# A change to a kernel

A Trainium2 kernel in Tile. Each change is traced through the code before it is run; then its result is given, and at the end why.

## The inputs

From the reference program:

~~~python
D_MODEL = 2048
BATCH = 1
SEQ = 256
DEPTH = 1
DEC_BATCH = 1
DEC_SEQ = 256
PAST_LEN = 128
D_MIX = D_MODEL
W_RG = D_MIX // 2
RG_BLOCKS = 4
RG_BS = W_RG // RG_BLOCKS
RG_C = 8.0
CONV_W = 4
CONV_LEFT = 2
GLA_HEADS = 4
GLA_DV = (D_MIX - W_RG) // GLA_HEADS
GLA_DK = GLA_DV // 2
GK_RANK = 16
GATE_NORM = 16.0
CHUNK = 64
D_FF = 4 * D_MODEL
EPS = 1e-6
QK_W = GLA_HEADS * GLA_DK
V_W = GLA_HEADS * GLA_DV
P_IN = 2 * W_RG + 2 * QK_W + 2 * V_W + 2 * GK_RANK
kernel_name = 'hymba_style_rglru_gla_encoder'
_drawn_inputs = setup_inputs
def setup_inputs(seed: int = 0) -> dict:
    key = jax.random.key(seed)
    ks = jax.random.split(key, 32)
    f32 = jnp.float32
    def nrm(k, shape, scale):
        return scale * jax.random.normal(k, shape, f32)
    def gain(k, n):
        return 1.0 + 0.05 * jax.random.normal(k, (DEPTH, n), f32)
    def lam(k):
        u = jax.random.uniform(k, (DEPTH, W_RG), f32, 0.9, 0.999)
        sg = u ** (1.0 / RG_C)
        return jnp.log(sg) - jnp.log1p(-sg)
    return {
        'x_prompt': jax.random.normal(ks[0], (BATCH, SEQ, D_MODEL), f32),
        'x_sample': jax.random.normal(ks[1], (DEC_BATCH, DEC_SEQ, D_MODEL), f32),
        'norm_mix_pre': gain(ks[2], D_MODEL),
        'w_in': nrm(ks[3], (DEPTH, D_MODEL, P_IN), D_MODEL ** -0.5),
        'rg_conv_w': nrm(ks[4], (DEPTH, CONV_W, W_RG), CONV_W ** -0.5),
        'rg_conv_b': nrm(ks[5], (DEPTH, W_RG), 0.02),
        'rg_a_w_fwd': nrm(ks[6], (DEPTH, RG_BLOCKS, RG_BS, RG_BS), RG_BS ** -0.5),
        'rg_a_b_fwd': nrm(ks[7], (DEPTH, W_RG), 0.02),
        'rg_i_w_fwd': nrm(ks[8], (DEPTH, RG_BLOCKS, RG_BS, RG_BS), RG_BS ** -0.5),
        'rg_i_b_fwd': nrm(ks[9], (DEPTH, W_RG), 0.02),
        'rg_lambda_fwd': lam(ks[10]),
        'rg_a_w_bwd': nrm(ks[11], (DEPTH, RG_BLOCKS, RG_BS, RG_BS), RG_BS ** -0.5),
        'rg_a_b_bwd': nrm(ks[12], (DEPTH, W_RG), 0.02),
        'rg_i_w_bwd': nrm(ks[13], (DEPTH, RG_BLOCKS, RG_BS, RG_BS), RG_BS ** -0.5),
        'rg_i_b_bwd': nrm(ks[14], (DEPTH, W_RG), 0.02),
        'rg_lambda_bwd': lam(ks[15]),
        'gla_gk_w_fwd': nrm(ks[16], (DEPTH, GK_RANK, QK_W), GK_RANK ** -0.5),
        'gla_gk_b_fwd': nrm(ks[17], (DEPTH, QK_W), 0.1),
        'gla_gk_w_bwd': nrm(ks[18], (DEPTH, GK_RANK, QK_W), GK_RANK ** -0.5),
        'gla_gk_b_bwd': nrm(ks[19], (DEPTH, QK_W), 0.1),
        'gla_norm': gain(ks[20], GLA_DV),
        'w_out': nrm(ks[21], (DEPTH, D_MIX, D_MODEL), D_MIX ** -0.5),
        'norm_mix_post': gain(ks[22], D_MODEL),
        'norm_ffn_pre': gain(ks[23], D_MODEL),
        'w_up': nrm(ks[24], (DEPTH, D_MODEL, D_FF), D_MODEL ** -0.5),
        'w_down': nrm(ks[25], (DEPTH, D_FF, D_MODEL), D_FF ** -0.5),
        'norm_ffn_post': gain(ks[26], D_MODEL),
    }
def setup_inputs(seed=0):
    import zlib
    import numpy as np
    out = dict(_drawn_inputs(seed))
    spreads = {}
    factors = {'rg_a_b_fwd': 40.523,
     'rg_i_b_fwd': 23.885,
     'rg_a_b_bwd': 42.371,
     'rg_i_b_bwd': 21.993,
     'gla_gk_b_fwd': 3.536,
     'gla_gk_b_bwd': 3.623}
    for name, (base, spread) in spreads.items():
        noise = np.random.default_rng([zlib.crc32(name.encode()), seed]).standard_normal(out[name].shape)
        drawn = base * np.exp(spread * noise) if base else spread * noise
        out[name] = __import__('jax').numpy.asarray(drawn.astype(out[name].dtype))
    for name, factor in factors.items():
        out[name] = (out[name] * factor).astype(out[name].dtype)
    return out
~~~

## The kernel

This version passes the check below.

~~~python
from collections import deque
from contextlib import ExitStack
import concourse.bass as bass
import concourse.tile as tile
from concourse import mybir
from concourse._compat import with_exitstack
from concourse.masks import make_identity
F32 = mybir.dt.float32
F32R = mybir.dt.float32r
I32 = mybir.dt.int32
AF = mybir.ActivationFunctionType
ALU = mybir.AluOpType
PSUM = bass.MemoryType.PSUM
DRAM = bass.MemoryType.DRAM
P = 128
D = 2048
KD = D // P
TOK = 512
SEQ = 256
NT = TOK // P
H = 4
DK = 128
DV = 256
CH = 64
RANK = 16
FF = 4 * D
NG = 8
GF = FF // P // NG
EPS = 1e-6
VC = 352
C_CONVW = 0
C_CONVB = 32
C_AF, C_IF, C_AB, C_IB = 40, 48, 56, 64
C_LAM = 72
C_GKF, C_GKB = 88, 92
C_GN = 96
NVEC = 98
class Item:
    def __init__(self, src, n, mm, pre=None, post=None):
        self.src, self.n, self.mm, self.pre, self.post = src, n, mm, pre, post
@with_exitstack
def hymba_kernel(ctx: ExitStack, tc: tile.TileContext, x, wz, wv, wg, wo, wu, wd, vec, gkw, nw, out):
    nc = tc.nc
    act, dve, pe, pool = nc.scalar, nc.vector, nc.tensor, nc.gpsimd
    const = ctx.enter_context(tc.tile_pool(name="const", bufs=1))
    ring = ctx.enter_context(tc.tile_pool(name="ring", bufs=3))
    actp = ctx.enter_context(tc.tile_pool(name="actp", bufs=1))
    mrp = ctx.enter_context(tc.tile_pool(name="mrp", bufs=1))
    psp = ctx.enter_context(tc.tile_pool(name="psp", bufs=1, space=PSUM))
    drp = ctx.enter_context(tc.tile_pool(name="drp", bufs=1, space=DRAM))
    ctx.enter_context(tc.manual_schedule())
    def bank(i):
        return psp.tile([P, 512], F32, tag=f"b{i}", name=f"b{i}")
    items = []
    raws, splits = {}, {}
    state = {"dma": 0, "split": 0}
    def issue_dma(upto):
        while state["dma"] <= upto and state["dma"] < len(items):
            i = state["dma"]
            r = ring.tile([P, 1024], F32, tag="raw", name="raw")
            nc.sync.dma_start(out=r[:, :items[i].n], in_=items[i].src)
            raws[i] = r
            state["dma"] += 1
    def issue_split(upto):
        while state["split"] <= upto and state["split"] < len(items):
            i = state["split"]
            n = items[i].n
            r = raws.pop(i)
            hi = ring.tile([P, 1024], F32R, tag="whi", name="whi")
            lo = ring.tile([P, 1024], F32R, tag="wlo", name="wlo")
            act.copy(hi[:, :n], r[:, :n])
            dve.tensor_tensor(out=lo[:, :n], in0=r[:, :n], in1=hi[:, :n].bitcast(F32), op=ALU.subtract)
            splits[i] = (hi, lo)
            state["split"] += 1
    queues = [deque(), deque()]
    def pop():
        for q in queues:
            if q:
                q.popleft()()
    vecs = const.tile([P, NVEC], F32, name="vecs")
    gkw_sb = const.tile([48, 512], F32, name="gkw_sb")
    ident = const.tile([P, P], F32, name="ident")
    ones = const.tile([P, P], F32, name="ones")
    maskf = const.tile([P, P], I32, name="maskf")
    maskb = const.tile([P, P], I32, name="maskb")
    smask = const.tile([P, 520], F32, name="smask")
    nsp = const.tile([P, 32], F32, name="nsp")
    lrT = const.tile([48, TOK], F32, name="lrT")
    stat = const.tile([P, 48], F32, name="stat")
    half = const.tile([P, 1], F32, name="half")
    mr = mrp.tile([P, KD, TOK], F32, tag="mr", name="mr")
    def mr_row(t):
        return mr[:, 4 * t:4 * t + 4, :].rearrange("p a b -> p (a b)")
    for t in range(NT):
        nc.sync.dma_start(out=mr_row(t), in_=x[t * P:(t + 1) * P, :])
    actH = actp.tile([P, KD, TOK], F32R, tag="actH", name="actH")
    actL = actp.tile([P, KD, TOK], F32R, tag="actL", name="actL")
    def table(name):
        if state.get("table") != name:
            act.preload_act_table_set(name)
            state["table"] = name
    def rstd_of(dst, src, n):
        pool.tensor_scalar(out=dst, in0=src, scalar1=1.0 / n, scalar2=EPS, op0=ALU.mult, op1=ALU.add)
        pool.tensor_tensor(out=dst, in0=dst, in1=half, op=ALU.pow)
    def split_T(h, t, j, b):
        ps = bank(b)
        for i in range(4):
            k = 4 * j + i
            pe.transpose(out=ps[:, i * P:(i + 1) * P], in_=h[:, k * P:(k + 1) * P], identity=ident)
        v = ps.rearrange("p (a b) -> p a b", b=P)
        hi = actH[:, 4 * j:4 * j + 4, t * P:(t + 1) * P]
        lo = actL[:, 4 * j:4 * j + 4, t * P:(t + 1) * P]
        act.copy(hi, v)
        dve.tensor_tensor(out=lo, in0=v, in1=hi.bitcast(F32), op=ALU.subtract)
    p1 = {}
    vs = {}
    def triple(ps, a, b, first, last):
        (ah, al), (bh, bl) = a, b
        pe.matmul(ps, lhsT=ah, rhs=bh, start=first, stop=False)
        pe.matmul(ps, lhsT=ah, rhs=bl, start=False, stop=False)
        pe.matmul(ps, lhsT=al, rhs=bh, start=False, stop=last)
    def v_mm(c, kp):
        def mm(hi, lo):
            if kp == 0:
                p1["vps"] = [bank(4 * (c % 2) + t) for t in range(NT)]
            for t in range(NT):
                ps = p1["vps"][t]
                for kk in range(2):
                    k = 2 * kp + kk
                    sl = slice(t * P, (t + 1) * P)
                    triple(ps[:, :VC], (actH[:, k, sl], actL[:, k, sl]),
                           (hi[:, kk * VC:(kk + 1) * VC], lo[:, kk * VC:(kk + 1) * VC]),
                           kp == 0 and kk == 0, kp == 7 and kk == 1)
        return mm
    def v_post(c):
        def post():
            v = p1["v"]
            for t in range(NT):
                ps = p1["vps"][t]
                if c == 0:
                    dve.tensor_copy(p1["lr"][:, t, :], ps[:, 0:48])
                    act.copy(v[:, t, 0:16], ps[:, 16:32])
                    act.copy(v[:, t, 16:VC - 32], ps[:, 48:VC])
                else:
                    o = c * VC - 32
                    (act.copy if t % 2 else dve.tensor_copy)(v[:, t, o:o + VC], ps[:, :VC])
            if c == 0:
                queues[0].append(lambda: None)
                queues[0].append(lr_transpose)
                queues[0].append(lr_evac)
        return post
    def lr_transpose():
        p1["lrps"] = bank(0)
        for t in range(NT):
            pe.transpose(out=p1["lrps"][:48, t * P:(t + 1) * P], in_=p1["lr"][:, t, :], identity=ident)
    def lr_evac():
        act.copy(lrT, p1["lrps"][:48, :])
    for c in range(3):
        for kp in range(8):
            items.append(Item(wv[c, kp], 2 * VC, v_mm(c, kp), None, v_post(c) if kp == 7 else None))
    items[0].pre = lambda: open_p1()
    rot = {"n": 0}
    MAINB = [0, 1, 6, 7]
    def main_bank():
        b = bank(MAINB[rot["n"] % 4])
        rot["n"] += 1
        return b
    def zT_items(f, evac):
        st = {}
        def mk(hf):
            def mm(hi, lo):
                if hf == 0:
                    st["ps"] = main_bank()
                for kk in range(8):
                    k = 8 * hf + kk
                    sl = slice(kk * P, (kk + 1) * P)
                    triple(st["ps"], (hi[:, sl], lo[:, sl]), (actH[:, k, :], actL[:, k, :]), k == 0, k == 15)
            return mm
        items.append(Item(wz[f, 0], 1024, mk(0)))
        items.append(Item(wz[f, 1], 1024, mk(1), None, lambda: evac(st["ps"])))
    def wk(tag, dt=F32, shape=(P, TOK)):
        return p1["pool"].tile(list(shape), dt, tag=tag, name=tag)
    gd = {}
    def q_evac(h):
        def f(ps):
            q = wk("q")
            act.activation(q, ps, AF.Copy, scale=DK ** -0.5)
            gd["q", h] = q
        return f
    def k_evac(h):
        def f(ps):
            k = wk("k")
            dve.tensor_copy(k, ps)
            gd["k", h] = k
            steps = gla_steps(h)
            queues[0].extend(steps)
        return f
    def rev(t, lo, hi):
        return t[:, lo:hi][:, ::-1]
    def gla_steps(h):
        s = {}
        mA = mr[:, 8 + 2 * h, :]
        mB = mr[:, 9 + 2 * h, :]
        hv = slice(h * DV, (h + 1) * DV)
        v = p1["v"]
        def lg(d, b):
            ps = bank(b)
            pe.matmul(ps, lhsT=gkw_sb[32 * d:32 * d + RANK, h * DK:(h + 1) * DK],
                      rhs=lrT[32 * d:32 * d + RANK, :], start=True, stop=True)
            s["lg", d] = ps
        tmp = {}
        def dec_a():
            table("exp_and_others")
            for d in range(2):
                ps = s["lg", d]
                bias = vecs[:, (C_GKF, C_GKB)[d] + h:(C_GKF, C_GKB)[d] + h + 1]
                tmp[d] = (wk("t1"), wk("t2")) if d == 0 else (mA, mB)
                m, e = tmp[d]
                act.activation(e, ps, AF.Abs, bias=bias)
                act.activation(e, e, AF.Exp, scale=-1.0)
                dve.tensor_scalar(out=m, in0=ps, scalar1=bias, scalar2=0.0, op0=ALU.add, op1=ALU.min)
        def dec_b():
            table("natural_log")
            for d in range(2):
                m, e = tmp[d]
                act.activation(e, e, AF.Ln, bias=1.0)
                dve.tensor_tensor(out=m, in0=m, in1=e, op=ALU.subtract)
                if d == 0:
                    dve.tensor_tensor_scan(out=e, data0=smask[:, 0:TOK], data1=m, initial=0.0,
                                           op0=ALU.mult, op1=ALU.add)
                else:
                    dve.tensor_tensor_scan(out=rev(e, 0, TOK), data0=rev(smask, 1, TOK + 1), data1=rev(m, 0, TOK),
                                           initial=0.0, op0=ALU.mult, op1=ALU.add)
                c3 = e.rearrange("p (c i) -> p c i", i=CH)
                last = c3[:, :, CH - 1:CH] if d == 0 else c3[:, :, 0:1]
                dve.tensor_tensor(out=m.rearrange("p (c i) -> p c i", i=CH), in0=last.to_broadcast([P, 8, CH]),
                                  in1=c3, op=ALU.subtract)
        def dec_c():
            table("exp_and_others")
            for d in range(2):
                m, e = tmp[d]
                c3 = e.rearrange("p (c i) -> p c i", i=CH)
                last = c3[:, :, CH - 1:CH] if d == 0 else c3[:, :, 0:1]
                qe, ke, ks = wk(f"qe{d}"), wk(f"ke{d}"), wk(f"ks{d}")
                dec = p1["dec"].tile([P, 8], F32, tag=f"dec{d}", name=f"dec{d}")
                act.activation(qe, e, AF.Exp, scale=1.0 / 16)
                act.activation(ke, e, AF.Exp, scale=-1.0 / 16)
                act.activation(ks, m, AF.Exp, scale=1.0 / 16)
                act.activation(dec, last.rearrange("p a b -> p (a b)"), AF.Exp, scale=1.0 / 16)
                q, k = gd["q", h], gd["k", h]
                dve.tensor_tensor(out=qe, in0=qe, in1=q, op=ALU.mult)
                dve.tensor_tensor(out=ke, in0=ke, in1=k, op=ALU.mult)
                dve.tensor_tensor(out=ks, in0=ks, in1=k, op=ALU.mult)
                s["qe", d], s["ke", d], s["ks", d], s["dec", d] = qe, ke, ks, dec
        def attn(d, b):
            ps = bank(b)
            for t in range(NT):
                sl = slice(t * P, (t + 1) * P)
                pe.matmul(ps[:, sl], lhsT=s["ke", d][:, sl], rhs=s["qe", d][:, sl], start=True, stop=True)
            s["at", d] = ps
        def select(d):
            dst = (mA, mB)[d]
            pool.memset(dst, 0.0)
            m = (maskf, maskb)[d]
            for t in range(NT):
                sl = slice(t * P, (t + 1) * P)
                dve.copy_predicated(out=dst[:, sl], mask=m, data=s["at", d][:, sl])
            if d == 1:
                dve.tensor_tensor(out=mA, in0=mA, in1=mB, op=ALU.add)
        def ksT(d, b):
            ps = bank(b)
            for t in range(NT):
                sl = slice(t * P, (t + 1) * P)
                pe.transpose(out=ps[:, sl], in_=s["ks", d][:, sl], identity=ident)
            s["ktps", d] = ps
        def ksT_evac(d):
            kt = wk(f"ke{d}")
            act.copy(kt, s["ktps", d])
            s["kt", d] = kt
        def kv(d, c, b):
            ps = bank(b)
            r0 = (c % 2) * CH
            for sq in range(2):
                t = 2 * sq + c // 2
                pe.matmul(ps[:, sq * DV:(sq + 1) * DV], lhsT=s["kt", d][r0:r0 + CH, t * P:(t + 1) * P],
                          rhs=v[r0:r0 + CH, t, hv], start=True, stop=True)
            s["kv", d, c] = ps
        order = {0: [0, 1, 2], 1: [3, 2, 1]}
        home = {(0, 0): "ks0", (0, 1): "t1", (0, 2): "t2", (1, 0): "ks1", (1, 1): "t3", (1, 2): None}
        def state_up(d, n):
            c = order[d][n]
            nxt = c + 1 if d == 0 else c - 1
            tg = home[d, n]
            S = mB if tg is None else wk(tg)
            ps = s["kv", d, c]
            if n == 0:
                dve.tensor_copy(S, ps)
            else:
                prev = s["S", d, c]
                for sq in range(2):
                    sl = slice(sq * DV, (sq + 1) * DV)
                    dve.scalar_tensor_tensor(out=S[:, sl], in0=prev[:, sl],
                                             scalar=s["dec", d][:, 4 * sq + c:4 * sq + c + 1],
                                             in1=ps[:, sl], op0=ALU.mult, op1=ALU.add)
            s["S", d, nxt] = S
        def o_intra(m, b):
            ps = bank(b)
            s["o", m] = ps
            vv = slice(h * DV + m * P, h * DV + (m + 1) * P)
            for t in range(NT):
                sl = slice(t * P, (t + 1) * P)
                pe.matmul(ps[:, sl], lhsT=v[:, t, vv], rhs=mA[:, sl], start=(t == 0), stop=False)
        def o_inter(d, m):
            ps = s["o", m]
            cs = (1, 2, 3) if d == 0 else (0, 1, 2)
            for c in cs:
                for sq in range(2):
                    o = sq * DV + m * P
                    sl = slice(sq * SEQ + c * CH, sq * SEQ + (c + 1) * CH)
                    pe.matmul(ps[:, sl], lhsT=s["S", d, c][:, o:o + P], rhs=s["qe", d][:, sl],
                              start=False, stop=(d == 1 and c == cs[-1] and sq == 1))
        def s0():
            lg(0, 3)
            lg(1, 4)
        def s4():
            attn(0, 2)
            attn(1, 3)
            ksT(0, 4)
            ksT(1, 5)
        def s5():
            select(0)
            select(1)
            ksT_evac(0)
            ksT_evac(1)
            kv(0, 0, 2)
            kv(0, 1, 3)
            kv(0, 2, 4)
            kv(1, 3, 5)
        def s6():
            for n in range(3):
                state_up(0, n)
            state_up(1, 0)
            kv(1, 2, 2)
            kv(1, 1, 3)
            for m in range(2):
                o_intra(m, 4 + m)
                o_inter(0, m)
        def s7():
            state_up(1, 1)
            state_up(1, 2)
            for m in range(2):
                o_inter(1, m)
        def s8():
            for m in range(2):
                dst = (mA, mB)[m]
                act.copy(dst, s["o", m])
                sq = wk(f"ke{m}")
                act.activation(sq, s["o", m], AF.Square)
                s["sq", m] = sq
            ps = bank(2)
            for m in range(2):
                pe.matmul(ps, lhsT=ones, rhs=s["sq", m], start=(m == 0), stop=(m == 1))
            s["ss"] = ps
        def s9():
            r = wk("rs")
            table("sqrt_and_others")
            act.activation(r, s["ss"], AF.Sqrt, scale=1.0 / DV, bias=stat[:, 47:48])
            dve.reciprocal(out=r, in_=r)
            for m in range(2):
                dst = (mA, mB)[m]
                dve.scalar_tensor_tensor(out=dst, in0=dst, scalar=vecs[:, C_GN + m:C_GN + m + 1], in1=r,
                                         op0=ALU.mult, op1=ALU.mult)
            gd["done", h] = True
        return [s0, dec_a, dec_b, dec_c, s4, s5, s6, s7, s8, s9]
    rg = {}
    def rx_evac(ft):
        n, m = divmod(ft, 2)
        def f(ps):
            xp = p1["xp"]
            act.copy(xp[:, :, 2:2 + SEQ], ps.rearrange("p (s t) -> p s t", s=2))
            xc = wk(f"xc{m}")
            x3 = xc.rearrange("p (s t) -> p s t", s=2)
            dve.tensor_scalar(out=x3, in0=xp[:, :, 0:SEQ], scalar1=vecs[:, C_CONVW + ft:C_CONVW + ft + 1],
                              scalar2=vecs[:, C_CONVB + ft:C_CONVB + ft + 1], op0=ALU.mult, op1=ALU.add)
            for j in range(1, 4):
                c = C_CONVW + 8 * j + ft
                dve.scalar_tensor_tensor(out=x3, in0=xp[:, :, j:j + SEQ], scalar=vecs[:, c:c + 1], in1=x3,
                                         op0=ALU.mult, op1=ALU.add)
            if m == 0:
                rg["xch"] = wk("xch", F32R, (P, 2, TOK))
                rg["xcl"] = wk("xcl", F32R, (P, 2, TOK))
            act.copy(rg["xch"][:, m, :], xc)
            dve.tensor_tensor(out=rg["xcl"][:, m, :], in0=xc, in1=rg["xch"][:, m, :].bitcast(F32), op=ALU.subtract)
            rg["xc", m] = xc
        return f
    def gate_item(ft):
        n, m = divmod(ft, 2)
        s = {}
        cols = (C_AF, C_IF, C_AB, C_IB)
        def mm(hi, lo):
            for g in range(4):
                ps = main_bank()
                for kt in range(2):
                    sl = slice((2 * g + kt) * P, (2 * g + kt + 1) * P)
                    triple(ps, (hi[:, sl], lo[:, sl]), (rg["xch"][:, kt, :], rg["xcl"][:, kt, :]), kt == 0, kt == 1)
                s["ps", g] = ps
        def post():
            table("sigmoid_and_others")
            for g in range(4):
                o = wk(f"g{g}")
                act.activation(o, s["ps", g], AF.Sigmoid, bias=vecs[:, cols[g] + ft:cols[g] + ft + 1])
                s["g", g] = o
            s["T", 0], s["T", 1] = mr[:, ft, :], wk("T")
            for d in range(2):
                act.activation(s["T", d], s["g", 2 * d], AF.Tanh, scale=nsp[:, 16 + 8 * d + ft:17 + 8 * d + ft])
            queues[1].extend([r1, lambda: r2(0), lambda: r2(1)])
        def r1():
            table("exp_and_others")
            for d in range(2):
                act.activation(s["g", 2 * d], s["g", 2 * d], AF.Exp, scale=nsp[:, 8 * d + ft:8 * d + ft + 1])
            table("sqrt_and_others")
            for d in range(2):
                act.activation(s["T", d], s["T", d], AF.Sqrt)
            xc = rg["xc", m]
            for d in range(2):
                dve.tensor_tensor(out=s["g", 2 * d + 1], in0=s["g", 2 * d + 1], in1=xc, op=ALU.mult)
        def r2(d):
            a, i, T = s["g", 2 * d], s["g", 2 * d + 1], s["T", d]
            dve.scalar_tensor_tensor(out=T, in0=a, scalar=1.0, in1=T, op0=ALU.add, op1=ALU.mult)
            dve.tensor_tensor(out=i, in0=i, in1=T, op=ALU.mult)
            for sq in range(2):
                lo, hi = sq * SEQ, (sq + 1) * SEQ
                w = (lambda t: t[:, lo:hi]) if d == 0 else (lambda t: rev(t, lo, hi))
                dve.tensor_tensor_scan(out=w(T), data0=w(a), data1=w(i), initial=0.0, op0=ALU.mult, op1=ALU.add)
            if d == 1:
                dve.tensor_tensor(out=mr[:, ft, :], in0=s["T", 0], in1=s["T", 1], op=ALU.add)
                rg["done", ft] = True
        items.append(Item(wg[ft], 1024, mm, None, post))
    def g_evac(j):
        def f(ps):
            assert gd.get(("done", j // 2))
            t = wk("q")
            table("sigmoid_and_others")
            act.activation(t, ps, AF.Sigmoid)
            dve.tensor_tensor(out=t, in0=t, in1=ps, op=ALU.mult)
            dve.tensor_tensor(out=mr[:, 8 + j, :], in0=mr[:, 8 + j, :], in1=t, op=ALU.mult)
        return f
    def gate_evac(j):
        def f(ps):
            assert rg.get(("done", j))
            t, u = wk("k"), wk("q")
            table("sigmoid_and_others")
            act.activation(t, ps, AF.Square)
            dve.tensor_scalar(out=t, in0=t, scalar1=0.044715, scalar2=1.0, op0=ALU.mult, op1=ALU.add)
            dve.tensor_tensor(out=t, in0=t, in1=ps, op=ALU.mult)
            act.activation(u, t, AF.Tanh, scale=0.7978845608028654)
            dve.scalar_tensor_tensor(out=u, in0=u, scalar=1.0, in1=ps, op0=ALU.add, op1=ALU.mult)
            dve.scalar_tensor_tensor(out=mr[:, j, :], in0=mr[:, j, :], scalar=0.5, in1=u, op0=ALU.mult, op1=ALU.mult)
        return f
    for n in range(4):
        zT_items(n, q_evac(n))
        if n:
            gate_item(2 * n - 2)
        zT_items(4 + n, k_evac(n))
        if n:
            gate_item(2 * n - 1)
        zT_items(8 + 2 * n, rx_evac(2 * n))
        zT_items(9 + 2 * n, rx_evac(2 * n + 1))
    for j in range(8):
        zT_items(24 + j, g_evac(j))
        if j < 2:
            gate_item(6 + j)
    for j in range(8):
        zT_items(16 + j, gate_evac(j))
    def open_p1():
        st = ExitStack()
        p1["stack"] = st
        p1["pool"] = st.enter_context(tc.tile_pool(name="p1", bufs=1))
        p1["dec"] = st.enter_context(tc.tile_pool(name="decp", bufs=1))
        p1["v"] = wk("v", F32, (P, NT, H * DV))
        p1["lr"] = wk("lr", F32, (P, NT, 48))
        p1["xp"] = wk("xp", F32, (P, 2, SEQ + 3))
        pool.memset(p1["xp"][:, :, 0:2], 0.0)
        pool.memset(p1["xp"][:, :, SEQ + 2:SEQ + 3], 0.0)
    p2 = {}
    KPO = [4, 5, 6, 7, 0, 1, 2, 3]
    def mix_split(kp, s):
        sl = slice(s * 256, (s + 1) * 256)
        ks = slice(2 * kp, 2 * kp + 2)
        act.copy(actH[:, ks, sl], mr[:, ks, sl])
        dve.tensor_tensor(out=actL[:, ks, sl], in0=mr[:, ks, sl], in1=actH[:, ks, sl].bitcast(F32), op=ALU.subtract)
    def open_p2():
        while queues[0] or queues[1]:
            pop()
        p1["stack"].close()
        p2["f"] = ctx.enter_context(tc.tile_pool(name="fp", bufs=1))
        p2["pool"] = ctx.enter_context(tc.tile_pool(name="p2", bufs=2))
        p2["wpost"] = p2["f"].tile([P, D], F32, tag="wpost", name="wpost")
        nc.sync.dma_start(out=p2["wpost"], in_=nw[1:2, :].to_broadcast([P, D]))
    def g2_mm(s, c, j, kp):
        def mm(hi, lo):
            if j == 0:
                b0 = 2 * (c % 2)
                p2["ps"] = [bank(b0), bank(b0 + 1)]
            for i in range(2):
                t = 2 * s + i
                sl = slice(t * P, (t + 1) * P)
                for kk in range(2):
                    k = 2 * kp + kk
                    triple(p2["ps"][i], (actH[:, k, sl], actL[:, k, sl]),
                           (hi[:, kk * 512:(kk + 1) * 512], lo[:, kk * 512:(kk + 1) * 512]),
                           j == 0 and kk == 0, j == 7 and kk == 1)
        return mm
    def g2_pre(s, c, j):
        def pre():
            if s == 0 and c == 0:
                if j == 0:
                    open_p2()
                    mix_split(KPO[0], 0)
                if j < 7:
                    mix_split(KPO[j + 1], 0)
            if s == 0 and c == 1:
                mix_split(KPO[j], 1)
            if c == 0 and j == 0:
                p2["mw"] = [p2["pool"].tile([P, D], F32, tag=f"mw{i}", name=f"mw{i}", bufs=1) for i in range(2)]
            if s == 0 and c == 2 and j == 0:
                nc.sync.dma_start(out=mr_row(0), in_=x[0:P, :])
                nc.sync.dma_start(out=mr_row(1), in_=x[P:2 * P, :])
                nc.sync.dma_start(out=mr_row(3), in_=nw[2:3, :].to_broadcast([P, D]))
        return pre
    def g2_post(s, c):
        def post():
            for i in range(2):
                t = 2 * s + i
                ps = p2["ps"][i]
                sl = slice(c * 512, (c + 1) * 512)
                dve.tensor_tensor(out=p2["mw"][i][:, sl], in0=ps, in1=p2["wpost"][:, sl], op=ALU.mult)
                jk = p2["pool"].tile([P, 512], F32, tag="jk", name="jk")
                act.activation(jk, ps, AF.Square, accum_out=stat[:, 4 + 4 * t + c:5 + 4 * t + c])
                if c == 3:
                    queues[0].extend(tail_steps(t, p2["mw"][i]))
        return post
    x1d = drp.tile([TOK, D], F32, name="x1d")
    def tail_steps(t, mw):
        slot = mr_row(t % 2)
        rs = stat[:, 20 + t:21 + t]
        rs2 = stat[:, 24 + t:25 + t]
        def a():
            dve.tensor_reduce(out=rs, in_=stat[:, 4 + 4 * t:8 + 4 * t], axis=mybir.AxisListType.X, op=ALU.add)
            rstd_of(rs, rs, D)
            dve.scalar_tensor_tensor(out=mw, in0=mw, scalar=rs, in1=slot, op0=ALU.mult, op1=ALU.add)
            act.activation(slot, mw, AF.Square, accum_out=rs2)
            rstd_of(rs2, rs2, D)
        def b():
            nc.scalar.dma_start(out=x1d[t * P:(t + 1) * P, :], in_=mw)
            dve.scalar_tensor_tensor(out=slot, in0=mw, scalar=rs2, in1=mr_row(3), op0=ALU.mult, op1=ALU.mult)
        def c():
            split_T(slot, t, 0, 4)
            split_T(slot, t, 1, 5)
        def d():
            split_T(slot, t, 2, 6)
            split_T(slot, t, 3, 7)
            if t < 2:
                nc.scalar.dma_start(out=slot, in_=x[(t + 2) * P:(t + 3) * P, :])
        return [a, b, c, d]
    for s in range(2):
        for c in range(4):
            for j, kp in enumerate(KPO):
                items.append(Item(wo[c, kp], 1024, g2_mm(s, c, j, kp), g2_pre(s, c, j),
                                  g2_post(s, c) if j == 7 else None))
    def up_items(g, fi, banks, sl):
        st = {}
        w = sl.stop - sl.start
        ft = g * GF + fi
        def mk(hf):
            def mm(hi, lo):
                if g == 0 and fi == 0 and hf == 0 and sl.start == 0:
                    p2["fH"] = p2["f"].tile([P, GF, TOK], F32R, tag="fH", name="fH")
                    p2["fL"] = p2["f"].tile([P, GF, TOK], F32R, tag="fL", name="fL")
                if hf == 0:
                    st["ps"] = bank(banks[fi % len(banks)])
                for kk in range(8):
                    k = 8 * hf + kk
                    ws = slice(kk * P, (kk + 1) * P)
                    triple(st["ps"][:, :w], (hi[:, ws], lo[:, ws]), (actH[:, k, sl], actL[:, k, sl]), k == 0, k == 15)
            return mm
        def post():
            ps = st["ps"][:, :w]
            r = p2["pool"].tile([P, 512], F32, tag="jk", name="jk")
            f = p2["pool"].tile([P, 512], F32, tag="ft", name="ft")
            act.activation(r[:, :w], ps, AF.Relu)
            dve.scalar_tensor_tensor(out=f[:, :w], in0=ps, scalar=0.0, in1=r[:, :w], op0=ALU.max, op1=ALU.mult)
            act.copy(p2["fH"][:, fi, sl], f[:, :w])
            dve.tensor_tensor(out=p2["fL"][:, fi, sl], in0=f[:, :w], in1=p2["fH"][:, fi, sl].bitcast(F32),
                              op=ALU.subtract)
        items.append(Item(wu[ft, 0], 1024, mk(0)))
        items.append(Item(wu[ft, 1], 1024, mk(1), None, post))
    def down_items(g):
        last = g == NG - 1
        for c in range(4):
            st = {}
            for kp in range(4):
                def mm(hi, lo, c=c, kp=kp, st=st):
                    if kp == 0:
                        b0 = 4 if c % 2 == 0 else 0
                        st["ps"] = [bank(b0 + t) for t in range(NT)]
                    for t in range(NT):
                        sl = slice(t * P, (t + 1) * P)
                        for kk in range(2):
                            k = 2 * kp + kk
                            triple(st["ps"][t], (p2["fH"][:, k, sl], p2["fL"][:, k, sl]),
                                   (hi[:, kk * 512:(kk + 1) * 512], lo[:, kk * 512:(kk + 1) * 512]),
                                   k == 0, k == GF - 1)
                def post(c=c, st=st):
                    cs = slice(c * 512, (c + 1) * 512)
                    for t in range(NT):
                        y = p2["y"][:, t, cs]
                        if g == 0:
                            if t % 2:
                                act.copy(y, st["ps"][t])
                            else:
                                dve.tensor_copy(y, st["ps"][t])
                            continue
                        dve.tensor_tensor(out=y, in0=st["ps"][t], in1=y, op=ALU.add)
                        if last:
                            jk = p2["pool"].tile([P, 512], F32, tag="jk", name="jk")
                            act.activation(jk, y, AF.Square, accum_out=stat[:, 4 + 4 * t + c:5 + 4 * t + c])
                            dve.tensor_tensor(out=y, in0=y, in1=p2["wpost2"][:, cs], op=ALU.mult)
                    if last and c == 3:
                        for t in range(NT):
                            final(t)
                def pre(c=c, kp=kp):
                    if g == 0 and c == 0 and kp == 0:
                        while queues[0]:
                            pop()
                        p2["y"] = mrp.tile([P, NT, D], F32, tag="mr", name="y")
                        p2["wpost2"] = p2["f"].tile([P, D], F32, tag="wpost", name="wpost2")
                        nc.sync.dma_start(out=p2["wpost2"], in_=nw[3:4, :].to_broadcast([P, D]))
                    if last and c == 0 and kp == 0:
                        p2["x1"] = actp.tile([P, NT, D], F32, tag="actH", name="x1")
                        for t in range(NT):
                            nc.scalar.dma_start(out=p2["x1"][:, t, :], in_=x1d[t * P:(t + 1) * P, :])
                items.append(Item(wd[g, c, kp], 1024, mm, pre, post if kp == 3 else None))
    def final(t):
        rs = stat[:, 20 + t:21 + t]
        dve.tensor_reduce(out=rs, in_=stat[:, 4 + 4 * t:8 + 4 * t], axis=mybir.AxisListType.X, op=ALU.add)
        rstd_of(rs, rs, D)
        dve.scalar_tensor_tensor(out=p2["x1"][:, t, :], in0=p2["y"][:, t, :], scalar=rs, in1=p2["x1"][:, t, :],
                                 op0=ALU.mult, op1=ALU.add)
        (nc.sync, nc.scalar)[t % 2].dma_start(out=out[t * P:(t + 1) * P, :], in_=p2["x1"][:, t, :])
    for fi in range(GF):
        up_items(0, fi, [0, 1, 2, 3], slice(0, 256))
    for fi in range(GF):
        up_items(0, fi, [4, 5, 6, 7], slice(256, 512))
    for g in range(NG):
        if g:
            for fi in range(GF):
                up_items(g, fi, [4, 5, 6, 7], slice(0, TOK))
        down_items(g)
    make_identity(nc, ident)
    pool.memset(half, -0.5)
    p0s = ExitStack()
    p0 = p0s.enter_context(tc.tile_pool(name="p0", bufs=2))
    wpre = p0.tile([P, D], F32, name="wpre", bufs=1)
    nc.scalar.dma_start(out=wpre, in_=nw[0:1, :].to_broadcast([P, D]))
    nc.scalar.dma_start(out=vecs, in_=vec)
    nc.scalar.dma_start(out=gkw_sb, in_=gkw)
    issue_dma(2)
    for t in range(NT):
        hh = p0.tile([P, D], F32, tag="h", name="h")
        act.activation(hh, mr_row(t), AF.Square, accum_out=stat[:, t:t + 1])
        rstd_of(stat[:, t:t + 1], stat[:, t:t + 1], D)
        dve.scalar_tensor_tensor(out=hh, in0=mr_row(t), scalar=stat[:, t:t + 1], in1=wpre, op0=ALU.mult, op1=ALU.mult)
        for j in range(4):
            split_T(hh, t, j, (4 * t + j) % 8)
    pool.memset(ones, 1.0)
    pool.memset(stat[:, 47:48], EPS)
    pool.memset(smask, 1.0)
    pool.memset(smask[:, 0:512].rearrange("p (c i) -> p c i", i=CH)[:, :, 0:1], 0.0)
    pool.memset(smask[:, 512:513], 0.0)
    mt = p0.tile([P, 2, P], F32, name="mt", bufs=1)
    pool.affine_select(out=mt[:, 0, :], in_=ones, pattern=[[1, P]], compare_op=ALU.is_ge, fill=0.0, base=0,
                       channel_multiplier=-1)
    pool.affine_select(out=mt[:, 1, :], in_=ones, pattern=[[-1, P]], compare_op=ALU.is_ge, fill=0.0, base=0,
                       channel_multiplier=1)
    pool.memset(mt[0:CH, 0, CH:P], 0.0)
    pool.memset(mt[CH:P, 1, 0:CH], 0.0)
    dve.tensor_copy(maskf, mt[:, 0, :])
    dve.tensor_copy(maskb, mt[:, 1, :])
    lam = vecs[:, C_LAM:C_LAM + 16]
    e = p0.tile([P, 6, 16], F32, name="sp", bufs=1)
    table("natural_log_exp_and_others")
    act.activation(e[:, 0], lam, AF.Abs)
    act.activation(e[:, 0], e[:, 0], AF.Exp, scale=-1.0)
    dve.tensor_scalar(out=e[:, 1], in0=e[:, 0], scalar1=2.0, scalar2=None, op0=ALU.add)
    dve.reciprocal(out=e[:, 1], in_=e[:, 1])
    dve.tensor_tensor(out=e[:, 1], in0=e[:, 0], in1=e[:, 1], op=ALU.mult)
    dve.tensor_tensor(out=e[:, 2], in0=e[:, 1], in1=e[:, 1], op=ALU.mult)
    dve.memset(e[:, 3], 2.0 / 17)
    for k in range(15, 0, -2):
        dve.tensor_tensor(out=e[:, 3], in0=e[:, 3], in1=e[:, 2], op=ALU.mult)
        dve.tensor_scalar(out=e[:, 3], in0=e[:, 3], scalar1=2.0 / k, scalar2=None, op0=ALU.add)
    dve.tensor_tensor(out=e[:, 3], in0=e[:, 3], in1=e[:, 1], op=ALU.mult)
    dve.tensor_scalar(out=e[:, 4], in0=lam, scalar1=-1.0, scalar2=0.0, op0=ALU.mult, op1=ALU.max)
    dve.tensor_tensor(out=e[:, 3], in0=e[:, 3], in1=e[:, 4], op=ALU.add)
    dve.tensor_scalar(out=nsp[:, 0:16], in0=e[:, 3], scalar1=-8.0, scalar2=None, op0=ALU.mult)
    dve.tensor_scalar(out=nsp[:, 16:32], in0=e[:, 3], scalar1=4.0, scalar2=None, op0=ALU.mult)
    p0s.close()
    issue_split(2)
    issue_dma(5)
    for i, it in enumerate(items):
        if it.pre:
            it.pre()
        it.mm(*splits.pop(i))
        pop()
        issue_split(i + 3)
        issue_dma(i + 6)
        if it.post:
            it.post()
_INS = ["x", "wz", "wv", "wg", "wo", "wu", "wd", "vec", "gkw", "nw"]
def _pack(inputs):
    import numpy as np
    g = {k: np.asarray(v) for k, v in inputs.items()}
    c = np.ascontiguousarray
    a = {}
    a["x"] = c(np.concatenate([g["x_prompt"].reshape(-1, D), g["x_sample"].reshape(-1, D)], 0))
    w = g["w_in"][0]
    rx, rgt, q, k, v, gg, lrf, lrb = np.split(w, [1024, 2048, 2560, 3072, 4096, 5120, 5136], axis=1)
    z = np.concatenate([q, k, rx, rgt, gg], 1)
    def stat_tiles(m):
        n = m.shape[1] // P
        return c(m.reshape(2, 8, P, n, P).transpose(3, 0, 2, 1, 4).reshape(n, 2, P, 1024))
    a["wz"] = stat_tiles(z)
    vv = np.concatenate([lrf, v[:, :16], lrb, v[:, 16:]], 1)
    a["wv"] = c(vv.reshape(8, 2, P, 3, VC).transpose(3, 0, 2, 1, 4).reshape(3, 8, P, 2 * VC))
    gates = np.stack([g[n][0] for n in ("rg_a_w_fwd", "rg_i_w_fwd", "rg_a_w_bwd", "rg_i_w_bwd")], 0)
    a["wg"] = c(gates.reshape(4, 4, 2, P, 2, P).transpose(1, 4, 3, 0, 2, 5).reshape(8, P, 1024))
    def mov_tiles(m):
        n = m.shape[0] // 256
        return c(m.reshape(n, 2, P, 4, 512).transpose(3, 0, 2, 1, 4).reshape(4, n, P, 1024))
    a["wo"] = mov_tiles(g["w_out"][0])
    a["wu"] = stat_tiles(g["w_up"][0])
    a["wd"] = c(g["w_down"][0].reshape(NG, 4, 2, P, 4, 512).transpose(0, 4, 1, 3, 2, 5).reshape(NG, 4, 4, P, 1024))
    cols = [g["rg_conv_w"][0].reshape(4, 8, P).transpose(2, 0, 1).reshape(P, 32)]
    for n in ("rg_conv_b", "rg_a_b_fwd", "rg_i_b_fwd", "rg_a_b_bwd", "rg_i_b_bwd", "rg_lambda_fwd", "rg_lambda_bwd",
              "gla_gk_b_fwd", "gla_gk_b_bwd", "gla_norm"):
        cols.append(g[n][0].reshape(-1, P).T)
    a["vec"] = c(np.concatenate(cols, 1))
    gk = np.zeros((48, 512), g["gla_gk_w_fwd"].dtype)
    gk[0:16] = g["gla_gk_w_fwd"][0]
    gk[32:48] = g["gla_gk_w_bwd"][0]
    a["gkw"] = gk
    a["nw"] = c(np.stack([g[n][0] for n in ("norm_mix_pre", "norm_mix_post", "norm_ffn_pre", "norm_ffn_post")], 0))
    return a
def kernel(**inputs):
    import concourse.bacc as _bacc
    import concourse.tile as _tile
    from concourse import mybir as _mybir
    from concourse.bass_utils import run_bass_kernel_spmd as _run
    packed = _pack(inputs)
    nc = _bacc.Bacc("TRN2", target_bir_lowering=False, num_devices=1)
    arrays, args = {}, []
    for name in _INS:
        arr = packed[name]
        arrays[f"in_{name}_dram"] = arr
        args.append(nc.dram_tensor(f"in_{name}_dram", arr.shape, _mybir.dt.from_np(arr.dtype), kind="ExternalInput").ap())
    args.append(nc.dram_tensor("out_0_dram", (TOK, D), F32, kind="ExternalOutput").ap())
    with _tile.TileContext(nc) as tc:
        hymba_kernel(tc, *args)
    r = _run(nc, [arrays], core_ids=[0])
    o = r.results[0]["out_0_dram"]
    return o[:SEQ].reshape(1, SEQ, D), o[SEQ:].reshape(1, SEQ, D)
~~~

## The check

Each version is built for the chip and then run in the instruction-level simulator with its race detector on. The run must end, and the outputs must be finite and agree with the reference within bounds. A version can fail by a data race, a semaphore race, a deadlock, NaN or inf, wrong values, a read of memory that it has not written, or a refusal by the build. The simulator fills memory that was never written with NaN and refuses most reads of bytes that still belong to an earlier tile. Tile gives a tile its slot at its first write; tiles of one tag take their slots in the order in which the code first writes them, while other ready work may be reordered; a deadlock over slots is found when the kernel is built.

## Change 1, to the kernel above

~~~diff
--- before.py
+++ after.py
@@ -122,7 +122,7 @@
     def v_mm(c, kp):
         def mm(hi, lo):
             if kp == 0:
-                p1["vps"] = [bank(4 * (c % 2) + t) for t in range(NT)]
+                p1["vps"] = [bank(4 * ((c + 1) % 2) + t) for t in range(NT)]
             for t in range(NT):
                 ps = p1["vps"][t]
                 for kk in range(2):
@@ -150,7 +150,7 @@
                 queues[0].append(lr_evac)
         return post
     def lr_transpose():
-        p1["lrps"] = bank(0)
+        p1["lrps"] = bank(4)
         for t in range(NT):
             pe.transpose(out=p1["lrps"][:48, t * P:(t + 1) * P], in_=p1["lr"][:, t, :], identity=ident)
     def lr_evac():
@@ -178,6 +178,7 @@
             return mm
         items.append(Item(wz[f, 0], 1024, mk(0)))
         items.append(Item(wz[f, 1], 1024, mk(1), None, lambda: evac(st["ps"])))
+        return items[-1]
     def wk(tag, dt=F32, shape=(P, TOK)):
         return p1["pool"].tile(list(shape), dt, tag=tag, name=tag)
     gd = {}
@@ -328,22 +329,22 @@
             ksT(0, 4)
             ksT(1, 5)
         def s5():
+            ksT_evac(0)
+            ksT_evac(1)
             select(0)
             select(1)
-            ksT_evac(0)
-            ksT_evac(1)
-            kv(0, 0, 2)
-            kv(0, 1, 3)
-            kv(0, 2, 4)
-            kv(1, 3, 5)
+            kv(0, 0, 4)
+            kv(0, 1, 5)
+            kv(0, 2, 2)
+            kv(1, 3, 3)
         def s6():
             for n in range(3):
                 state_up(0, n)
             state_up(1, 0)
-            kv(1, 2, 2)
-            kv(1, 1, 3)
+            kv(1, 2, 4)
+            kv(1, 1, 5)
             for m in range(2):
-                o_intra(m, 4 + m)
+                o_intra(m, 2 + m)
                 o_inter(0, m)
         def s7():
             state_up(1, 1)
@@ -357,6 +358,7 @@
                 sq = wk(f"ke{m}")
                 act.activation(sq, s["o", m], AF.Square)
                 s["sq", m] = sq
+        def s8b():
             ps = bank(2)
             for m in range(2):
                 pe.matmul(ps, lhsT=ones, rhs=s["sq", m], start=(m == 0), stop=(m == 1))
@@ -371,7 +373,7 @@
                 dve.scalar_tensor_tensor(out=dst, in0=dst, scalar=vecs[:, C_GN + m:C_GN + m + 1], in1=r,
                                          op0=ALU.mult, op1=ALU.mult)
             gd["done", h] = True
-        return [s0, dec_a, dec_b, dec_c, s4, s5, s6, s7, s8, s9]
+        return [s0, dec_a, dec_b, dec_c, s4, s5, s6, s7, s8, s8b, s9]
     rg = {}
     def rx_evac(ft):
         n, m = divmod(ft, 2)
@@ -471,7 +473,7 @@
         if j < 2:
             gate_item(6 + j)
     for j in range(8):
-        zT_items(16 + j, gate_evac(j))
+        last_g1 = zT_items(16 + j, gate_evac(j))
     def open_p1():
         st = ExitStack()
         p1["stack"] = st
@@ -489,6 +491,13 @@
         ks = slice(2 * kp, 2 * kp + 2)
         act.copy(actH[:, ks, sl], mr[:, ks, sl])
         dve.tensor_tensor(out=actL[:, ks, sl], in0=mr[:, ks, sl], in1=actH[:, ks, sl].bitcast(F32), op=ALU.subtract)
+    def g1_end(post):
+        def f():
+            mix_split(KPO[0], 0)
+            mix_split(KPO[1], 0)
+            post()
+        return f
+    last_g1.post = g1_end(last_g1.post)
     def open_p2():
         while queues[0] or queues[1]:
             pop()
@@ -516,8 +525,7 @@
             if s == 0 and c == 0:
                 if j == 0:
                     open_p2()
-                    mix_split(KPO[0], 0)
-                if j < 7:
+                elif j < 7:
                     mix_split(KPO[j + 1], 0)
             if s == 0 and c == 1:
                 mix_split(KPO[j], 1)
@@ -562,7 +570,8 @@
             split_T(slot, t, 3, 7)
             if t < 2:
                 nc.scalar.dma_start(out=slot, in_=x[(t + 2) * P:(t + 3) * P, :])
-        return [a, b, c, d]
+        nop = lambda: None
+        return [a, nop, b, nop, c, nop, d]
     for s in range(2):
         for c in range(4):
             for j, kp in enumerate(KPO):
~~~

### Trace

1. The diff, hunk by hunk.
   - `v_mm`: the banks become 4-7, 0-3, 4-7 for c = 0, 1, 2.
   - `lr_transpose`: bank 0 becomes bank 4.
   - `zT_items` returns its second item.
   - `s5`: `ksT_evac` moves before `select`, and the kv banks become 4, 5, 2, 3.
   - `s6`: kv(1,·) goes to banks 4 and 5, `o_intra` to banks 2 and 3.
   - `s8` is split, so a head has 11 queue steps instead of 10.
   - `last_g1` and `g1_end`: two `mix_split` calls move into the last phase-1 post.
   - `g2_pre`: j = 0 only opens p2.
   - `tail_steps`: 7 entries instead of 4. These entries decide when the pool tag `mw{i}` (bufs=1) is last read.

2. V banks. Items 0-7 (c = 0) write banks 4-7, and the post of item 7 evacuates them. The pop of item 8 is the empty lambda, item 9 runs `lr_transpose` in bank 4, and item 10 reads it in `lr_evac`. Items 8-15 use banks 0-3. Item 16 takes bank 4 again, after that read. Item 24 starts the main rotation 0, 1, 6, 7. Bank 6 is evacuated by the post of item 23. This closes.

3. GLA banks within a head. `s4` fills 2, 3 (attn) and 4, 5 (ksT). `s5` reads 4 and 5 in `ksT_evac`, then 2 and 3 in `select`, and only then do the kv matmuls write 4, 5, 2, 3. `s6` reads all four in `state_up` before kv(1,2,4), kv(1,1,5) and `o_intra` in 2 and 3. `s7` reads 4 and 5. `s8` reads 2 and 3, and `s8b` takes bank 2 afterwards. Each old tile is read before its successor is written.

4. Accumulation flags in banks 2 and 3. `start=(t == 0)` clears the bits of the whole bank, so the columns of t = 1, 2, 3 are overwritten and `o_inter` adds. No other matmul enters that bank between `o_intra` in `s6` and the last `o_inter` in `s7`. This agrees with the Trainium skill's PSUM page on zero regions, so it closes.

5. Pop timing, since each head is one step longer. Items 0-23 are V. Then q0 is 24-25, k0 26-27, rx 28-31; q1 32-33, gate 34, k1 35-36, gate 37, rx 38-41; q2 42-43, gate 44, k2 45-46, gate 47, rx 48-51; q3 52-53, gate 54, k3 55-56, gate 57, rx 58-61; g0 62-63, gate 64, g1 65-66, gate 67, g2 68-69, and so on. Head 0 is queued in the post of 27, so its 11 steps take pops 28-38. Head 1 takes 39-49, head 2 takes 50-60 and head 3 takes 61-71.

6. Do the asserts in `g_evac` hold? They need head j//2: item 63 needs head 0 (38), item 69 (j = 2) needs head 1 (49), item 73 (j = 4) needs head 2 (60), item 77 (j = 6) needs head 3 (71). All hold, so there is no trace-time failure.

7. Is tag "q" (bufs=1 in pool p1) still read after its slot is wanted again? `dec_c` is the fourth step and reads `q, k = gd["q", h], gd["k", h]`. Head 0 reads at pop 31, and q1 is written in the post of 33. Head 1 reads at pop 42, with q2 written in the post of 43. Head 2 reads at pop 53, with q3 written in the post of 53. The main loop runs `pop()` before `it.post()`, so that one just holds.

8. Head 3: `s0` at 61, `dec_a` at 62, `dec_b` at 63, `dec_c` at 64. The post of item 63 is `g_evac(0)`: `t = wk("q")`, then `act.activation(t, ps, AF.Sigmoid)`. This is the first write of the next "q" tile, one item before `dve.tensor_tensor(out=qe, in0=qe, in1=q, op=ALU.mult)` of head 3 reads the old one. With 10 steps head 3 started at 58 and `dec_c` ran at 61, before 63.

9. What happens there? The Sigmoid needs the only "q" slot, which is free only after all accessors of the old tile, including head 3's multiply. That multiply follows, on VectorE, head 3's `act.activation(qe, e, AF.Exp, ...)`, which feeds it. The Exp stands behind the Sigmoid in ScalarE's stream, because the kernel opens `tc.manual_schedule()` and the code's order is kept. ScalarE is strict FIFO by the Trainium skill's TensorE page. The Sigmoid waits for the multiply, the multiply waits for the Exp, and the Exp waits behind the Sigmoid. The cycle is closed on every run.

10. The tail: a second case? The post of (s=0, c=3) queues 14 entries. Pops in s = 1, c = 0 are: j=0 a0, j=1 nop, j=2 b0, j=3 nop, j=4 c0, j=5 nop, j=6 d0, j=7 a1. Then `g2_post(1,0)` writes the new `mw1` at `dve.tensor_tensor(out=p2["mw"][i][:, sl], ...)`. But b1, which reads the old `mw1` in `nc.scalar.dma_start(out=x1d[...], in_=mw)` and in a VectorE multiply, is popped at c = 1, j = 1. With `bufs=1`, the new write waits for a VectorE read standing after it in the same stream. This is a second cycle. With 4 steps, b1 was popped at j = 5, before the post.

11. Remaining tail places. At s = 1, queue leftovers are drained by `while queues[0]: pop()` in the down-projection's `pre`. The up items for tokens 256-511 read `actH` columns of t = 2, 3. The post of (1,3) queues 14 entries, and the 16 items of the first up pass pop all of them before the second pass. The first pass uses banks 0-3 and the tail banks 4-7. This closes.

12. `g1_end`: the last item's post runs `mix_split(4, 0)` and `mix_split(5, 0)` over rows 8-11, which `g_evac(0..3)` finished by item 71. Their targets in `actH` and `actL` were last read by matmuls already issued for item 95, a tracked dependency. j = 1..6 of `g2_pre` then covers KPO[2] to KPO[7], so each pair is split once. This closes.

13. Weighing. The bank moves and the early splits hold. Two slot cycles exist. The one over "q" at item 63 comes first in program order, and the one over `mw1` is independent of it. Both are certain from the order of the code rather than from timing, and a slot cycle is found when the kernel is built. The forecast is a deadlock, first over the "q" slot.

Verdict before the run: it deadlocks (chance of passing: 3 in 100).

### Result

The version deadlocked.

~~~text
DeadlockException: Deadlock detected!
Tile b0_3108 (needed by I-3109, InstMatmult from kernel.py::119) is waiting for a slot of tag 'b0' (without tag= or offset=, a tile's tag is its name) of pool 'psp' (bufs=1); all of that tag's slots are held by b0_3003.
Tile q_3082 (needed by I-3084, InstActivation from kernel.py::446) is waiting for a slot of tag 'q' (without tag= or offset=, a tile's tag is its name) of pool 'p1' (bufs=1); all of that tag's slots are held by q_2552.
Tile raw_3142 (needed by I-3143, InstDMACopy from kernel.py::61) is waiting for a slot of tag 'raw' (without tag= or offset=, a tile's tag is its name) of pool 'ring' (bufs=3); all of that tag's slots are held by raw_2993, raw_3041, raw_3080.
If the tiles on a line above must be live at the same time, raise bufs= for their tag or give some of them another tag.
  line 777, in kernel: with _tile.TileContext(nc) as tc:
~~~

## Trying a fix

Steps 8 and 9 found it: `q_3082`, needed by the Sigmoid I-3084 of `g_evac(0)`, meets `q_2552`, head 3's tile, still unread by `dec_c`. The `b0` and `raw` waits are likely consequences. Step 10's separate `mw1` cycle is mended too.

~~~diff
--- before.py
+++ after.py
@@ -442,5 +442,5 @@
         def f(ps):
             assert gd.get(("done", j // 2))
-            t = wk("q")
+            t = wk("rs")
             table("sigmoid_and_others")
             act.activation(t, ps, AF.Sigmoid)
@@ -572,5 +572,5 @@
                 nc.scalar.dma_start(out=slot, in_=x[(t + 2) * P:(t + 3) * P, :])
         nop = lambda: None
-        return [a, nop, b, nop, c, nop, d]
+        return [a, b, nop, c, nop, d]
     for s in range(2):
         for c in range(4):
~~~

Tag `rs` already has this shape, so no space is added. Head 2 finishes with it at pop 60 and head 3 wants it at 71, before the post of 71. With six tail entries b1 is the eighth pop, just before `g2_post(1, 0)` writes `mw1`. The twelve final entries fit the first up pass of sixteen items. The remaining risk is an unseen order fault elsewhere in the shifted steps. Chance of passing: 92 in 100.

The patched version passed the check.

The run confirms the two edits together: the build orders every slot and the outputs agree, in the simulator and not on a chip. No run tested the `mw1` hunk alone. The patch cures the fault for the check and adds no wait that the slots do not need. It gives up the empty pop between `a` and `b` of each tail; `[a, nop, b, c, d]` would also place b1 eighth.

## Why change 1 failed

The rule comes from the code and the message: with `bufs=1` under `tc.manual_schedule()`, a new tile's first write must not stand in its engine's stream before an access of the old tile, or before an instruction that such an access waits for. With 10 steps a head, `dec_c` of head 3 was popped at 61, and with four tail entries b1 was popped at j = 5, so the same lines were safe. The rule for `mw1` is the same one, with the post of (1,0) as the writer.

On a chip. The build stops while the instructions are being ordered, so no program exists and nothing reaches a chip.

The trace in hindsight. The forecast was right, by the cause the message names. Steps 5 and 8 decided it, and step 9 closed the cycle.

The second fault, `mw1` in step 10, does not show in the failing run's message, and it was never run alone. The patched version lacks it, since the six tail entries pop b1 at c = 0, j = 7, before the post of (1,0). The pass also settles, for the simulator, the bank moves of steps 2 and 3 and the early splits of step 12.

To carry over. When a change adds steps to a queue drained one per item, recount at which item each later step is popped, and compare the last use of each tile with the first write of the tile that will need its slot. Where that write comes first in program order, look for a path from it back to that last use, through an engine's stream or a data dependency.
